# A change to a kernel

A Trainium2 kernel in raw Bass. Each change is traced through the code before it is run; then its result is given, and at the end why.

## The inputs

From the reference program:

~~~python
D_MODEL = 1024
BATCH = 1
SEQ = 256
DEPTH = 2
POOL_WINDOWS = (2, 4, 8, 16)
POOL_WIDTH = 512
POOL_GROUP = POOL_WIDTH // len(POOL_WINDOWS)
N_HEADS = 8
HEAD_DIM = 64
ATTN_WIDTH = N_HEADS * HEAD_DIM
MOBA_BLOCK = 256
MOBA_TOP_K = 3
Q_CHUNK = 64
ROPE_THETA = 10000.0
N_BRANCH = 2
IN_WIDTH = POOL_WIDTH + 3 * ATTN_WIDTH + N_BRANCH * D_MODEL
D_FF = 2816
EPS = 1e-6
NEG = -1e30
GRID_W = 64
NA_HEADS = 8
NA_HEAD_DIM = 64
NA_WIN_ROWS = 8
NA_WIN_COLS = 16
NA_W = NA_HEADS * NA_HEAD_DIM
RET_HEADS = 4
RET_QK_DIM = 128
RET_V_DIM = 256
RET_CHUNK = 128
RET_QK_W = RET_HEADS * RET_QK_DIM
RET_V_W = RET_HEADS * RET_V_DIM
ROPE_BASE = 10000.0
IN_SIZES = (NA_W, NA_W, NA_W, RET_QK_W, RET_QK_W, RET_V_W, RET_V_W, D_MODEL, D_MODEL)
IN_SPLITS = tuple(int(s) for s in np.cumsum(IN_SIZES)[:-1])
D_IN = int(sum(IN_SIZES))
CONV_W = 3
PLE_DIM = 256
LN_EPS = 1e-5
GN_EPS = 1e-6
DEEPNORM_ALPHA = (2.0 * DEPTH) ** 0.25
DEEPNORM_BETA = (8.0 * DEPTH) ** -0.25
def setup_inputs(seed=0):
    out = dict(first_inputs(seed))
    for name, value in second_inputs(seed + 1).items():
        if name != "x":
            out[name + "_2"] = value
    return out
def setup_inputs(seed=0):
    import zlib
    import numpy as np
    out = dict(_drawn_inputs(seed))
    spreads = {}
    factors = {'q_norm': 4.513,
     'k_norm': 4.336,
     'na_rpb_2': 59.161,
     'ret_decay_f_2': 24.512,
     'ret_decay_b_2': 24.624,
     'w_branch_a_2': 2.713,
     'conv_b_2': 8.0}
    for name, (base, spread) in spreads.items():
        noise = np.random.default_rng([zlib.crc32(name.encode()), seed]).standard_normal(out[name].shape)
        drawn = base * np.exp(spread * noise) if base else spread * noise
        out[name] = __import__('jax').numpy.asarray(drawn.astype(out[name].dtype))
    for name, factor in factors.items():
        out[name] = (out[name] * factor).astype(out[name].dtype)
    return out
~~~

## The kernel

This version passes the check below. Parts that the changes do not touch are left out, as marked.

~~~python
from contextlib import ExitStack
import numpy as np
import concourse.bass as bass
from concourse import mybir
F32 = mybir.dt.float32
F32R = mybir.dt.float32r
ACT = mybir.ActivationFunctionType
ALU = mybir.AluOpType
P = 128
T = 256
D = 1024
DT = D // P
TT = T // P
DEPTH = 2
# ... lines 15 to 17 left out
HALVES = HEADS // 2
WINDOWS = (2, 4, 8, 16)
POOL_EDGE = max(WINDOWS)
# ... lines 21 to 31 left out
TURN = (HEAD_DIM // 2, RET_QK // 2)
SLOTS = 3
CHUNK = 2048
FFN_CHUNKS = 3 * PAIRS
MIX1 = 24
MIX2 = 42
# ... lines 38 to 43 left out
FT = 2 * D_FF // P
C_G1, C_B1, C_G2, C_B2, C_TAP, C_CONVB = 0, 8, 16, 24, 32, 32 + 3 * FT
# ... lines 46 to 48 left out
K_IDENT, K_MEAN, K_HEAD = 0, P, 2 * P
# ... lines 50 to 57 left out
    def __init__(self, sem, hybrid, second=0, setup=0, between=0):
        self.sem = sem
        self.per = (hybrid, second)
        self.before = (setup, setup + DEPTH * hybrid + between)
class Place:
    def __init__(self, kind, layer):
        self.kind, self.layer = kind, layer
    def at(self, signal, n):
        return self.layer * signal.per[self.kind] + (signal.before[self.kind] + n)
    def uses(self, c, turn=0):
        return self.layer * USES[self.kind] + (self.kind * DEPTH * USES[0] + c // SLOTS) + turn
def ffn_walk(eng, c0, step):
    for n, (kind, i) in enumerate((("A", 0), ("B", 0), ("A", 1), ("B", 1), ("D", 0))):
        step(kind, i, c0 + n, 0)
    with eng.Fori(0, PAIRS - 3) as turn:
        for n, (kind, lag) in enumerate((("A", 0), ("B", 0), ("D", 1))):
            step(kind, turn + (2 - lag), c0 + 5 + n, turn)
    for n, (kind, lag) in enumerate((("A", 0), ("B", 0), ("D", 1))):
        step(kind, PAIRS - 1 - lag, c0 + FFN_CHUNKS - 4 + n, 0)
    step("D", PAIRS - 1, c0 + FFN_CHUNKS - 1, 0)
def hybrid_and_neighbourhood_kernel(nc, xT, stream, cols1, cols2, pool_w, pT, rpb, consts, out):
    ctx = ExitStack()
    with ctx:
# ... lines 81 to 84 left out
        def signal(name, hybrid, second=0, setup=0, between=0):
            return Signal(sem(name), hybrid, second, setup, between)
        raw = sb("raw", [P, SLOTS, CHUNK])
        w_hi = sb("w_hi", [P, SLOTS, CHUNK], F32R)
        w_lo = sb("w_lo", [P, SLOTS, CHUNK], F32R)
# ... lines 90 to 127 left out
        work = area0
# ... lines 129 to 147 left out
        ple_out = area3
        ple_gate = area1
# ... lines 150 to 155 left out
        banks = [ctx.enter_context(nc.psum_tensor(f"bank{b}", [P, 2, T], F32)) for b in range(4)]
        gate_two = ctx.enter_context(nc.psum_tensor("gate_two", [P, 2, 2, T], F32))
        up_two = ctx.enter_context(nc.psum_tensor("up_two", [P, 2, 2, T], F32))
# ... lines 159 to 162 left out
        def flat(ap):
            return ap.rearrange("p a t -> p (a t)")
# ... lines 165 to 171 left out
        mean_of = konst[:, K_MEAN:K_MEAN + P]
# ... lines 173 to 177 left out
        earlier = konst[:, K_DIST + TT * T:K_DIST + 2 * TT * T]
        window = konst[:, K_WIN:K_WIN + GRID_W]
        edge = konst[:, K_EDGE:CONSTS].rearrange("p (g t) -> p g t", g=len(WINDOWS))
        raw_full = [sem(f"raw_full{s}") for s in range(SLOTS)]
        hi_ready = [sem(f"hi_ready{s}") for s in range(SLOTS)]
        lo_ready = [sem(f"lo_ready{s}") for s in range(SLOTS)]
        w_used = [sem(f"w_used{s}") for s in range(SLOTS)]
# ... lines 185 to 216 left out
        up_left = signal("up_left", 0, PAIRS)
        up_taps = signal("up_taps", 0, PAIRS)
        prod_ready = signal("prod_ready", 2 * PAIRS, PAIRS)
# ... lines 220 to 226 stand in the diff
        qk_ms = signal("qk_ms", 4)
        qk_var_ready = signal("qk_var_ready", 4)
        qk_rs_ready = signal("qk_rs_ready", 4)
# ... lines 230 to 232 left out
        qk_turned = [signal(f"qk_turned{b}", *(2 * 16 * P // half for half in TURN)) for b in range(2)]
# ... lines 234 to 282 left out
        ple_mul = signal("ple_mul", 0, 4)
        base_ready = signal("base_ready", 0, 4)
        first_done = signal("first_done", 0, 1)
        z_ready = signal("z_ready", 0, 4)
        shift_ready = signal("shift_ready", 0, 2)
        x_shifted = signal("x_shifted", 0, 2 * (HALVES - 1))
# ... lines 289 to 300 stand in the diff
        ln_rstd = signal("ln_rstd", 0, 2)
        ln_scaled = signal("ln_scaled", 0, 2 * DT)
# ... lines 303 to 305 left out
        def _(sp):
            sp.dma_start(col1[:, :, :].rearrange("p l c -> p (l c)"), cols1).then_inc(col1_in, 16)
            for j in range(HALVES):
                sp.dma_start(raw[:, 0, piece(j)], stream[0][:, piece(j)]).then_inc((piece_full[0] + [raw_full[0]])[j], 16)
            for j in range(HALVES):
                sp.dma_start(raw[:, 1, piece(j)], stream[1][:, piece(j)]).then_inc((piece_full[1] + [raw_full[1]])[j], 16)
            sp.dma_start(raw[:, 2, :], stream[2]).then_inc(raw_full[2], 16)
            sp.dma_start(konst[:, 0:K_COS1], consts[:, 0:K_COS1]).then_inc(matrices_in, 16)
            for s in range(SLOTS):
                sp.wait_ge(lo_ready[s], 1)
                sp.dma_start(raw[:, s, :], stream[SLOTS + s]).then_inc(raw_full[s], 16)
            sp.dma_start(konst[:, K_COS1:CONSTS], consts[:, K_COS1:CONSTS]).then_inc(konst_in, 16)
            sp.dma_start(col2[:, :, :].rearrange("p l c -> p (l c)"), cols2).then_inc(col2_in, 16)
            with sp.Fori(2, STREAM // SLOTS) as n:
                for s in range(SLOTS):
                    sp.wait_ge(lo_ready[s], n)
                    sp.dma_start(raw[:, s, :], stream[bass.ds(n * SLOTS + s, 1)].rearrange("a p n -> (a p) n")
                                 ).then_inc(raw_full[s], 16)
            for j in range(HALVES):
                sp.wait_ge(x_new.sem, (2 * DEPTH - 1) * DT + 2 * j + 2)
                sp.dma_start(out[:, j * 2 * T:(j + 1) * 2 * T], flat(x[:, 2 * j:2 * j + 2, :])).then_inc(out_done, 16)
            sp.wait_ge(out_done, HALVES * 16)
        @block.gpsimd
        def _(pool):
# ... lines 330 to 341 left out
            def rest(out, whole, upper):
                return pool.tensor_tensor(out, whole, upper.bitcast(F32), ALU.subtract)
# ... lines 344 to 356 stand in the diff
                here = Place(0, layer)
                norm(here, 0)
                if layer == 0:
                    pool.wait_ge(raw_full[2], 32)
# ... lines 361 to 368 left out
                for k in range(len(WINDOWS)):
# ... lines 370 to 373 left out
                    pool.tensor_tensor(sums[k % 2][:, k:4, back:T], src[:, k:4, back:T], src[:, k:4, 0:T - back],
                                       ALU.add).then_inc(pool_step.sem, 1)
# ... lines 376 to 378 left out
                for b in range(2):
                    first = sums[b][:, b:4:2, 0:POOL_EDGE]
                    pool.tensor_tensor(first, first, edge[:, b:4:2, :], ALU.mult).then_inc(pool_step.sem, 1)
                pool.wait_ge(pool_step.sem, here.at(pool_step, 10))
                for g in range(len(WINDOWS)):
                    pool.tensor_tensor(sums[g % 2][:, g, :], sums[g % 2][:, g, :],
                                       small[:, 3 + g:4 + g].broadcast_to([P, T]), ALU.mult).then_inc(pool_step.sem, 1)
# ... lines 386 to 390 left out
            def load_tables(l, n):
# ... lines 392 to 397 left out
                pool.tensor_tensor(rows, rows, masks, ALU.add).then_inc(bias_ready.sem, 1)
            pool.wait_ge(pool_y.sem, DEPTH)
            load_tables(0, 1)
            for layer in range(DEPTH):
# ... lines 402 to 405 left out
                for h in range(RET_HEADS):
                    pool.tensor_tensor(decays[:, h, :], later, cur[:, C_LF + h:C_LF + h + 1].broadcast_to([P, TT * T]),
                                       ALU.mult).then_inc(dist_step.sem, 1)
                    pool.tensor_tensor(backward[:, h, :], earlier, cur[:, C_LB + h:C_LB + h + 1].broadcast_to([P, TT * T]),
                                       ALU.mult).then_inc(dist_step.sem, 1)
# ... lines 411 to 433 left out
        def _(act):
            def split_hi(s, uses):
                act.wait_ge(raw_full[s], (uses + 1) * 16)
                act.activation(w_hi[:, s, :], raw[:, s, :], ACT.Copy).then_inc(hi_ready[s], 1)
            def chunk_done(here, c, turn=0):
                act.wait_ge(w_used[c % SLOTS], here.uses(c, turn) + 1)
            def split_after(here, c, turn=0):
                split_hi(c % SLOTS, here.uses(c, turn) + 1)
# ... lines 442 to 444 left out
            def norm_input(here, n, gains, pairs):
                if n == 0:
                    act.wait_ge(col1_in, 16)
                for j in pairs:
                    act.wait_ge(x_ready.sem, here.at(x_ready, HALVES * (n - 1) + j + 1))
                    for k in (2 * j, 2 * j + 1):
                        act.activation(br_hi[:, k, :], x[:, k, :], ACT.Copy, scale=gains[:, k:k + 1]).then_inc(xg_hi.sem, 1)
# ... lines 452 to 463 left out
            def hidden_upper(here, n, place=hid_hi):
                act.wait_ge(prod_ready.sem, here.at(prod_ready, n + 1))
                act.activation(place[:, 0:2, :], hidden, ACT.Copy).then_inc(hid_hi_ready.sem, 1)
# ... lines 467 to 501 left out
            def turn_halves(here, n, two):
                half, place = TURN[here.kind], turned_places[here.kind][n % 2]
# ... lines 504 to 537 left out
            for layer in range(DEPTH):
# ... lines 539 to 544 left out
                for m in range(MIX1):
                    c = FFN_CHUNKS + m
                    chunk_done(here, c)
                    bank = banks[4 + m % 2]
                    if m < 4:
                        col = C_Q if m < 2 else C_K
                        act.activation(qk[:, 2 * m:2 * m + 2, :], bank[:, :, :], ACT.Copy, scale=cur[:, col:col + 1]
                                       ).then_inc(mix_evac.sem, 1)
                        if m >= 2:
                            act.wait_ge(qk_ms.sem, here.at(qk_ms, m - 1))
                        act.activation(qk_sq[:, m % 2, :], flat(bank[:, :, :]), ACT.Square).then_inc(qk_sq_ready.sem, 1)
                    elif m < 6:
# ... lines 557 to 561 left out
                        e.then_inc(mix_evac.sem, 1)
                    if m in (1, 2, 4, 5):
                        p = m - 1 if m < 3 else m - 2
                        act.wait_ge(mix_evac.sem, here.at(mix_evac, p + 1))
# ... lines 566 to 627 left out
            for layer in range(DEPTH):
# ... lines 629 to 631 left out
                def variance(n):
                    act.wait_ge(var_ready.sem, here.at(var_ready, n + 1))
                    act.activation(ms[:, :], banks[7][:, 0, 0:TT], ACT.Identity, bias=eps5).then_inc(ln_var.sem, 1)
# ... lines 635 to 644 left out
                def shifted_squares(n, pairs):
                    if n == 1:
                        act.wait_ge(x_new.sem, here.at(x_new, DT))
                    for j in pairs:
                        act.wait_ge(c_ready.sem, here.at(c_ready, HALVES * n + j + 1))
                        act.activation(work[:, 2 * j:2 * j + 2, :], x[:, 2 * j:2 * j + 2, :], ACT.Square
                                       ).then_inc(c_sq.sem, 1)
                def offset_square(n):
                    act.wait_ge(offset_ready.sem, here.at(offset_ready, n + 1))
                    act.activation(offset_sq[:, :], banks[6][:, 1, :], ACT.Square).then_inc(offset_squared.sem, 1)
                for m in range(MIX2):
# ... lines 656 to 662 stand in the diff
                    elif m < 6:
                        act.activation(v_tok[:, :, (m - 4) * T:(m - 3) * T], bank[:, :, :], ACT.Copy
                                       ).then_inc(mix_evac.sem, 1)
                    elif m < 10:
                        two = ret_qk[:, 2 * (m - 6):2 * (m - 5), :]
                        act.activation(two, bank[:, :, :], ACT.Copy).then_inc(mix_evac.sem, 1)
                        if m == 6:
                            act.wait_ge(dist_ready.sem, here.at(dist_ready, RET_HEADS))
                        act.wait_ge(mix_evac.sem, here.at(mix_evac, m + 1))
                        turn_halves(here, m - 6, two)
                    elif m < 14:
                        if m == 13:
                            act.wait_ge(qk_ready.sem, here.at(qk_ready, 4))
                        act.activation(ret_v[:, :, (m - 10) * T:(m - 9) * T], bank[:, :, :], ACT.Copy
                                       ).then_inc(mix_evac.sem, 1)
                    elif m < 18:
                        if m == 14:
                            act.wait_ge(max_ready.sem, here.at(max_ready, HEADS))
                        act.activation(silu_g[:, 2 * (m - 14):2 * (m - 13), :], bank[:, :, :], ACT.Silu
                                       ).then_inc(mix_evac.sem, 1)
                    elif m < 22 or 24 <= m < 28:
# ... lines 684 to 686 left out
                        act.activation(gates2[:, 2 * j:2 * j + 2, :], bank[:, :, :], ACT.Sigmoid).then_inc(mix_evac.sem, 1)
                    elif m >= 38:
                        j = m - 38
                        if m >= 40:
                            act.wait_ge(ple_mul.sem, here.at(ple_mul, j - 1))
                        act.activation(ple_gate[:, j % 2, :], flat(bank[:, :, :]), ACT.Sigmoid).then_inc(mix_evac.sem, 1)
# ... lines 693 to 708 left out
                    if m == 24:
                        act.wait_ge(ple_in_sem, (layer + 1) * 16)
                        act.activation(ple_hi[:, :, :], ple_in[:, :, :], ACT.Copy).then_inc(ple_split_hi.sem, 1)
                    if 28 <= m < 31:
                        split_after(here, m)
                        merged_upper(here, merged2, br_hi, m - 28)
                    elif m == 31:
                        merged_upper(here, merged2, br_hi, m - 28)
                        split_after(here, m)
                    elif m == 33:
                        split_after(here, m)
                        shifted_squares(0, (0, 1))
# ... lines 721 to 742 stand in the diff
                def step(kind, i, c, turn):
                    final = c == CHUNKS[1] - 1
                    if c < CHUNKS[1] - 2:
                        chunk_done(here, c, turn)
                    if kind == "A":
                        lower_half(up_gate, gate_two).then_inc(gate_part.sem, 1)
                        act.wait_ge(gate_sum.sem, here.at(gate_sum, i + 1))
                        for a in range(2):
                            mid = cur[:, bass.ds(i * 2 + (C_TAP + FT + a), 1)]
                            add = cur[:, bass.ds(i * 2 + (C_CONVB + a), 1)]
                            e = act.activation(glu_a[:, a, :], up_gate[:, a, :], ACT.Identity, bias=add, scale=mid)
                        e.then_inc(gate_act.sem, 1)
                    if kind == "B":
                        if c == MIX2 + 1:
                            act.wait_ge(ple_mul.sem, here.at(ple_mul, 3))
# ... lines 758 to 763 left out
                        for a in range(2):
                            mid = cur[:, bass.ds(i * 2 + (C_TAP + FT + FT // 2 + a), 1)]
                            add = cur[:, bass.ds(i * 2 + (C_CONVB + FT // 2 + a), 1)]
# ... lines 767 to 794 left out
        def _(dve):
            def split_lo(s, uses):
                dve.wait_ge(hi_ready[s], uses + 1)
                dve.tensor_tensor(w_lo[:, s, :], raw[:, s, :], w_hi[:, s, :].bitcast(F32), ALU.subtract
                                  ).then_inc(lo_ready[s], 1)
            def chunk_done(here, c, turn=0):
                dve.wait_ge(w_used[c % SLOTS], here.uses(c, turn) + 1)
            def split_after(here, c, turn=0):
                split_lo(c % SLOTS, here.uses(c, turn) + 1)
# ... lines 804 to 811 left out
            def sum_squares(here, n):
                first = squares_of[n][:, 0:2, :]
                for j in range(1, HALVES):
# ... lines 815 to 817 left out
                    dve.tensor_tensor(first, first, squares_of[n][:, 2 * j:2 * j + 2, :], ALU.add).then_inc(sq_sum.sem, 1)
# ... lines 819 to 832 left out
            def ffn(here, c0, f, n_next, next_gains):
                final = c0 + FFN_CHUNKS - 1
                def scaled_gate(i):
                    dve.wait_ge(gate_sum.sem, here.at(gate_sum, i + (f * PAIRS + 1)))
                    dve.tensor_tensor(glu_a, glu_a, factors, ALU.mult).then_inc(gate_scaled.sem, 1)
                def scaled_up(i):
                    dve.wait_ge(up_sum.sem, here.at(up_sum, i + (f * PAIRS + 1)))
                    dve.tensor_tensor(glu_b, glu_b, factors, ALU.mult).then_inc(up_scaled.sem, 1)
                def product(i):
                    dve.wait_ge(up_scaled.sem, here.at(up_scaled, i + (f * PAIRS + 1)))
                    dve.wait_ge(gate_act.sem, here.at(gate_act, i + (f * PAIRS + 1)))
                    dve.tensor_tensor(hidden, glu_a, glu_b, ALU.mult).then_inc(prod_ready.sem, 1)
                def step(kind, i, c, turn):
# ... lines 846 to 874 left out
                    elif c == final:
                        for j in range(HALVES):
# ... lines 877 to 880 left out
                            two = x[:, 2 * j:2 * j + 2, :]
# ... lines 882 to 929 left out
            def split_lo_piece(s, j):
                dve.wait_ge(*((piece_hi[s], j + 1) if j < HALVES - 1 else (hi_ready[s], 1)))
                dve.tensor_tensor(w_lo[:, s, piece(j)], raw[:, s, piece(j)], w_hi[:, s, piece(j)].bitcast(F32), ALU.subtract
                                  ).then_inc(by_piece(lo_ready, s, piece_lo[s])[j], 1)
# ... lines 934 to 940 left out
            for layer in range(DEPTH):
# ... lines 942 to 944 left out
                for m in range(MIX1):
# ... lines 946 to 954 left out
                    if 6 <= m < 16:
                        branch, j = (m - 8) // HALVES, (m - 8) % HALVES
                        out = u[:, 2 * (m - 6):2 * (m - 5), :] if m < 8 else gates1[branch][:, 2 * j:2 * j + 2, :]
                        dve.tensor_tensor(out, banks[4 + m % 2][:, :, :], factors, ALU.mult).then_inc(mix_scaled.sem, 1)
# ... lines 959 to 963 left out
                    if 3 <= m < 7:
                        p = m - 3
                        two = qk[:, 2 * p:2 * p + 2, :]
                        turn_pairs(here, p, two, K_COS1, K_SIN1)
                        if p >= 2:
                            dve.wait_ge(qk_ready.sem, here.at(qk_ready, p + 1))
                            dve.wait_ge(k_spread.sem, here.at(k_spread, p - 1))
                            dve.tensor_tensor(two, two, banks[p][:, :, :], ALU.mult).then_inc(k_normed.sem, 1)
# ... lines 972 to 1008 left out
                    if m >= 20:
                        j = m - 20
                        two = x[:, 2 * j:2 * j + 2, :]
                        dve.tensor_tensor(two, two, banks[j][:, :, :], ALU.add).then_inc(x_ready.sem, 1)
# ... lines 1013 to 1024 left out
            dve.tensor_tensor(last[:, :, 0:RET_HEADS], steps[3][:, :, 0:RET_HEADS], steps[2][:, :, 0:RET_HEADS],
                              ALU.subtract).then_inc(decay_step, 1)
            dve.tensor_tensor(last[:, :, RET_HEADS:], steps[2][:, :, RET_HEADS:], steps[3][:, :, RET_HEADS:],
                              ALU.subtract).then_inc(decay_step, 1)
            dve.wait_ge(decay_step, 3)
            for layer in range(DEPTH):
# ... lines 1031 to 1041 left out
                def first_shifted(n):
                    dve.wait_ge(shift_ready.sem, here.at(shift_ready, n + 1))
                    dve.wait_ge(z_ready.sem, here.at(z_ready, 2 * n + 2))
                    dve.tensor_tensor(x[:, 0:2, :], x[:, 0:2, :], away, ALU.add).then_inc(c_ready.sem, 1)
                def input_shifted(n, j):
                    two = x[:, 2 * j:2 * j + 2, :]
                    if n == 0:
                        e = dve.scalar_tensor_tensor(out=two, in0=two, scalar=ALPHA, in1=away, op0=ALU.mult, op1=ALU.add)
                    else:
                        e = dve.tensor_tensor(two, two, away, ALU.add)
                    e.then_inc(x_shifted.sem, 1)
                def pair_shifted(n, j):
# ... lines 1054 to 1072 stand in the diff
                    for j in range(HALVES):
                        two = x[:, 2 * j:2 * j + 2, :]
                        dve.tensor_tensor(two, two, offset, ALU.subtract).then_inc(centred.sem, 1)
                def layer_norm(n, col, col_b, lower=True):
                    def shifted_lower(k):
                        dve.wait_ge(xs_hi.sem, here.at(xs_hi, DT * n + k + 1))
                        dve.scalar_tensor_tensor(out=br_lo[:, k, :], in0=work[:, k, :],
                                                 scalar=cur[:, col_b + k:col_b + k + 1],
                                                 in1=br_hi[:, k, :].bitcast(F32), op0=ALU.add, op1=ALU.subtract
                                                 ).then_inc(xs_ready.sem, 1)
                    dve.wait_ge(ln_rstd.sem, here.at(ln_rstd, n + 1))
                    for k in range(DT):
                        if k % 2 == 0:
                            dve.wait_ge(centred.sem, here.at(centred, HALVES * n + k // 2 + 1))
                        dve.scalar_tensor_tensor(out=work[:, k, :], in0=x[:, k, :], scalar=cur[:, col + k:col + k + 1],
                                                 in1=rstd_ln, op0=ALU.mult, op1=ALU.mult
                                                 ).then_inc(ln_scaled.sem, 1)
                        if lower and k >= 3:
                            shifted_lower(k - 3)
                    if lower:
                        for k in range(DT - 3, DT):
                            shifted_lower(k)
                for m in range(MIX2):
# ... lines 1096 to 1114 left out
                    if 0 <= m - 18 < RET_HEADS:
# ... lines 1116 to 1118 left out
                        dve.tensor_tensor(gated, gated, banks[6][:, :, :], ALU.mult).then_inc(ret_y.sem, 1)
# ... lines 1120 to 1140 left out
                    if m in (22, 23):
                        for a in range(2):
                            f = 4 * (m - 22) + 2 * a
                            if a == 0:
                                dve.wait_ge(mix_evac.sem, here.at(mix_evac, 22))
# ... lines 1146 to 1148 left out
                    if 28 <= m < 32:
# ... lines 1150 to 1152 left out
                        dve.wait_ge(mix_evac.sem, here.at(mix_evac, 26))
                        dve.tensor_tensor(part, part, banks[j % 2][:, :, :], ALU.mult).then_inc(branch_evac.sem, 1)
# ... lines 1155 to 1164 left out
                    elif m == 33:
                        first_shifted(0)
                        for j in range(1, HALVES):
                            input_shifted(0, j)
# ... lines 1169 to 1183 stand in the diff
                    if m >= 8 and m % 2 == 0 and (m - 8) // 2 < HALVES:
                        attention_lower(here, (m - 8) // 2)
# ... lines 1186 to 1193 stand in the diff
                    elif not 0 <= m - 16 < RET_HEADS:
                        split_after(here, m)
                def taps(out, bank, i, first, left, done, n):
                    for a in range(2):
                        w = cur[:, bass.ds(i * 2 + (first + a), 1)]
                        e = dve.scalar_tensor_tensor(out=out[:, a, 1:T], in0=bank[:, a, 0:T - 1], scalar=w,
                                                     in1=out[:, a, 1:T], op0=ALU.mult, op1=ALU.add)
                    e.then_inc(left.sem, 1)
                    dve.wait_ge(left.sem, here.at(left, n))
                    for a in range(2):
                        w = cur[:, bass.ds(i * 2 + (first + 2 * FT + a), 1)]
# ... lines 1205 to 1207 left out
                def step(kind, i, c, turn):
# ... lines 1209 to 1217 left out
                    if kind == "B":
# ... lines 1219 to 1231 left out
                        dve.tensor_tensor(hidden, glu_a, glu_b, ALU.mult).then_inc(prod_ready.sem, 1)
# ... lines 1233 to 1240 left out
                    elif final:
# ... lines 1242 to 1249 left out
                        first_shifted(1)
                        dve.wait_ge(acc_done.sem, here.at(acc_done, 2))
                        pair_shifted(1, 1)
# ... lines 1253 to 1268 stand in the diff
                pe.wait_ge(lo_ready[c % SLOTS], here.uses(c, turn) + 1)
            def product(out, whi, wlo, xhi, xlo, start, stop):
                pe.matmul(out, whi, xlo, start=start, stop=False, skip_group_check=True)
                pe.matmul(out, wlo, xhi, start=False, stop=False, skip_group_check=True)
                return pe.matmul(out, whi, xhi, start=False, stop=stop, skip_group_check=True)
            def features(c, outs, hi, lo, tiles, k_first=None, fresh=True, stop=True, tile_done=None):
                s, width = c % SLOTS, len(outs) * P
                def one(f, k):
                    at = k * width + f * P
                    return product(outs[f], w_hi[:, s, at:at + P], w_lo[:, s, at:at + P], hi[:, k, :], lo[:, k, :],
# ... lines 1279 to 1291 left out
            def halves(c, pair, parts, k_first=lambda k: None):
                s = c % SLOTS
                for k in range(DT):
                    k_first(k)
                    for f in range(2):
                        at = k * 2 * P + f * P
                        pe.matmul(pair[:, f, :, :], w_hi[:, s, at:at + P], parts[:, :, k, :], start=k == 0, stop=False,
                                  skip_group_check=True)
# ... lines 1300 to 1302 left out
            def two(bank):
# ... lines 1304 to 1332 left out
            def ffn_final(here, c, f):
                s = c % SLOTS
                for t in range(DT) if here.kind == 0 else (0, 2, 1, 3, 4, 5, 6, 7):
                    for k in range(2):
                        at = k * D + t * P
                        e = product(acc[t], w_hi[:, s, at:at + P], w_lo[:, s, at:at + P], att_hi[:, k, :],
# ... lines 1339 to 1346 left out
            def ffn(here, c0, f, start, parts):
                def step(kind, i, c, turn):
# ... lines 1349 to 1354 stand in the diff
                        else:
                            features(c, acc, hid_hi, hid_lo, 2, fresh=c == c0 + 4, stop=False)
                    elif not (c0 <= c < c0 + 3 and start(c)):
# ... lines 1358 to 1361 left out
                        if here.kind == 1 and c == c0 + FFN_CHUNKS - 3:
                            features(c, two(banks[6]), br_hi, br_lo, DT)
# ... lines 1364 to 1388 left out
            def weigh_values(here, j, keys):
# ... lines 1390 to 1393 left out
                for k in range(TT):
                    n = P * sum(k * P < keys[a] for a in range(TT))
                    for half in range(2):
                        rows = slice(HEAD_DIM * half, HEAD_DIM * (half + 1))
                        h = 2 * j + half
                        e = pe.matmul(banks[7][rows, j % 2, T - n:T], v_tok[:, k, h * HEAD_DIM:(h + 1) * HEAD_DIM],
                                      flat(softT[:, half, :, :])[:, at:at + n], start=k == 0, stop=k == TT - 1,
                                      skip_group_check=True)
# ... lines 1402 to 1407 left out
            for layer in range(DEPTH):
# ... lines 1409 to 1413 left out
                def norm_start(n, c0):
# ... lines 1415 to 1418 left out
                    def first_pieces(c):
                        def wait(k):
                            if c == c0:
                                unscaled(n)(k)
                            if k % 2 == 0:
                                pe.wait_ge(*((piece_lo[c], k // 2 + 1) if k // 2 < HALVES - 1 else (lo_ready[c], 1)))
# ... lines 1425 to 1443 left out
                for m in range(MIX1):
                    c = FFN_CHUNKS + m
                    bank = banks[4 + m % 2]
                    take(here, c)
                    if 2 <= m < 8:
                        pe.wait_ge(mix_evac.sem, here.at(mix_evac, m - 1))
# ... lines 1450 to 1467 left out
                    elif m == 20:
                        features(c, two(banks[m - 20]), in_hi, in_lo, DT, k_first=lambda k: pe.wait_ge(
# ... lines 1470 to 1491 left out
                    if m == 10:
                        pe.wait_ge(pool_d.sem, here.at(pool_d, 4))
                        pe.wait_ge(pool_w_ready.sem, here.at(pool_w_ready, 1))
                        for g in range(4):
                            e = pe.matmul(banks[g // 2][:, g % 2, :], pool_cur[:, g * P:(g + 1) * P], sums[g % 2][:, g, :],
                                          start=True, stop=True, skip_group_check=True)
# ... lines 1498 to 1504 left out
                        scores(here, (m - 7) // 2, CAUSAL_KEYS)
                ffn(here, FFN_CHUNKS + MIX1, 1, norm_start(2, FFN_CHUNKS + MIX1), br_parts)
# ... lines 1507 to 1523 stand in the diff
                                      start=f == 0 and a == 0, stop=False, skip_group_check=True)
                    pe.wait_ge(offset_squared.sem, here.at(offset_squared, n + 1))
                    for a in range(TT):
                        e = pe.matmul(banks[7][:, 0, a:a + 1], offset_sq[:, a * P:(a + 1) * P], minus_part,
                                      start=False, stop=True, skip_group_check=True)
                    e.then_inc(var_ready.sem, 1)
# ... lines 1530 to 1532 left out
                def settled(n):
                    def wait(k):
                        if n < 0:
                            pe.wait_ge(xg_ready.sem, xg_ready.before[1] - DT + k + 1)
# ... lines 1537 to 1543 stand in the diff
                    elif m == 22:
                        pe.wait_ge(ret_o.sem, here.at(ret_o, RET_HEADS))
                    elif m in (24, 25):
                        pe.wait_ge(mix_evac.sem, here.at(mix_evac, m - 3))
# ... lines 1548 to 1550 left out
                    elif m in (26, 27):
                        pe.wait_ge(mix_evac.sem, here.at(mix_evac, m - 3))
                    elif m in (30, 31, 32):
                        pe.wait_ge(branch_evac.sem, here.at(branch_evac, m - 27))
# ... lines 1555 to 1562 stand in the diff
                        tokens(m, bank, br_hi, br_lo)
                    elif m in (22, 23):
                        at = 2 * (m - 22)
                        if m == 22:
                            pe.wait_ge(att_ready.sem, here.at(att_ready, HALVES))
                        features(m, two(banks[at]) + two(banks[at + 1]), att_hi, att_lo, HALVES)
                    elif 28 <= m < 32:
                        features(m, two(banks[m % 2]), in_hi, in_lo, DT)
                    elif 32 <= m < 36:
                        features(m, two(banks[m - 32]), br_hi, br_lo, DT, k_first=None if m > 32 else lambda k: pe.wait_ge(
# ... lines 1573 to 1590 left out
                    if m % 2 == 1 and 0 <= (m - 5) // 2 < HALVES:
                        pe.wait_ge(mix_evac.sem, here.at(mix_evac, 4))
# ... lines 1593 to 1602 left out
                    if 0 <= m - 16 < RET_HEADS:
# ... lines 1604 to 1607 left out
                        for a in range(TT):
                            for k in range(TT):
                                e = pe.matmul(banks[h % 2][:, a, :], softT[:, h % 2, k, a * P:(a + 1) * P],
                                              ret_v[:, k, h * RET_V:(h + 1) * RET_V], start=k == 0, stop=k == TT - 1,
                                              skip_group_check=True)
                        e.then_inc(ret_pv.sem, 1)
                    if 0 <= m - 18 < RET_HEADS:
# ... lines 1615 to 1618 left out
                        for f in range(2):
                            for a in range(TT):
                                e = pe.transpose(banks[6][:, f, a * P:(a + 1) * P], soft[:, h % 2, a, f * P:(f + 1) * P], ident)
# ... lines 1622 to 1628 stand in the diff
                offset(1)
                variance(1)
                ln_factor(1)
# ... lines 1632 to 1640 left out
    for half, cos, sin in ((TURN[0], K_COS1, K_SIN1), (TURN[1], K_COS2, K_SIN2)):
# ... lines 1642 to 1672 left out
        at = i * T + (D_FF if kind == "B" else 0)
# ... lines 1674 to 1678 left out
def _columns(w, n, first=0):
    return [_tile(w, slice(None), slice(first + i * T, first + (i + 1) * T)) for i in range(n)]
def _stream(a):
# ... lines 1682 to 1690 left out
    for l in range(DEPTH):
# ... lines 1692 to 1696 left out
        for i in range(2):
            half = np.zeros((P, CHUNK), np.float32)
# ... lines 1699 to 1744 left out
~~~

## The check

Each version is built for the chip and then run in the instruction-level simulator with its race detector on. The run must end, and the outputs must be finite and agree with the reference within bounds. A version can fail by a data race, a semaphore race, a deadlock, NaN or inf, wrong values, a read of memory that it has not written, or a refusal by the build. The simulator fills memory that was never written with NaN and refuses most reads of bytes that still belong to an earlier tile.

## Change 1, to the kernel above

~~~diff
--- before.py
+++ after.py
@@ -220,7 +220,7 @@
         hid_hi_ready = signal("hid_hi_ready", 2 * PAIRS, PAIRS)
         hid_ready = signal("hid_ready", 2 * PAIRS, PAIRS)
         acc_done = signal("acc_done", 2 * (HALVES - 1), HALVES - 1)
-        mix_evac = signal("mix_evac", 6, 32)
+        mix_evac = signal("mix_evac", 6, 30)
         mix_scaled = signal("mix_scaled", 10)
         branch_evac = signal("branch_evac", 2, 6)
         qk_sq_ready = signal("qk_sq_ready", 4)
@@ -289,12 +289,12 @@
         c_ready = signal("c_ready", 0, 2 * HALVES)
         c_sq = signal("c_sq", 0, 2 * HALVES)
         c_sum1 = signal("c_sum1", 0, 2)
-        c_sum2 = signal("c_sum2", 0, 2)
-        csq_sum1 = signal("csq_sum1", 0, 2)
-        csq_sum2 = signal("csq_sum2", 0, 4)
+        c_sum2 = signal("c_sum2", 0, 1)
+        csq_sum = signal("csq_sum", 0, 2 * (HALVES - 1))
         offset_ready = signal("offset_ready", 0, 2)
         offset_squared = signal("offset_squared", 0, 2)
         centred = signal("centred", 0, 2 * HALVES)
+        half_hi = signal("half_hi", 0, 1)
         var_ready = signal("var_ready", 0, 2)
         ln_var = signal("ln_var", 0, 2)
         ln_rs = signal("ln_rs", 0, 2)
@@ -344,13 +344,11 @@
             def norm(here, n):
                 pool.wait_ge(ms_ready.sem, here.at(ms_ready, n + 1))
                 power(rs[:, :], ms[:, :]).then_inc(rs_ready.sem, 1)
-            def first_sums(here, n):
+            def first_sum(here, n):
                 pool.wait_ge(c_ready.sem, here.at(c_ready, HALVES * n + 2))
                 pool.tensor_tensor(c_sums, x[:, 0:2, :], x[:, 2:4, :], ALU.add).then_inc(c_sum1.sem, 1)
-                pool.wait_ge(c_sq.sem, here.at(c_sq, HALVES * n + 2))
-                pool.tensor_tensor(work[:, 0:2, :], work[:, 0:2, :], work[:, 2:4, :], ALU.add).then_inc(csq_sum1.sem, 1)
             def layer_norm(here, n):
-                first_sums(here, n)
+                first_sum(here, n)
                 pool.wait_ge(ln_var.sem, here.at(ln_var, n + 1))
                 power(rs[:, :], ms[:, :]).then_inc(ln_rs.sem, 1)
             for layer in range(DEPTH):
@@ -656,7 +654,7 @@
                     chunk_done(here, m)
                     if m == 0 and layer:
                         act.wait_ge(x_new.sem, here.at(x_new, 0))
-                    bank = banks[4 + m % 2 if m < 38 else m - 34]
+                    bank = banks[4 + m % 2 if m < 38 else m % 2]
                     if m < 4:
                         act.activation(qk[:, 2 * m:2 * m + 2, :], bank[:, :, :], ACT.Copy,
                                        scale=HEAD_DIM ** -0.5 if m < 2 else 1.0).then_inc(mix_evac.sem, 1)
@@ -721,22 +719,20 @@
                     elif m in (34, 35):
                         if m == 34:
                             split_after(here, m)
+                        if m == 35:
+                            s, half = m % SLOTS, CHUNK // 2
+                            act.wait_ge(raw_full[s], (here.uses(m) + 2) * 16)
+                            act.activation(w_hi[:, s, 0:half], raw[:, s, 0:half], ACT.Copy).then_inc(half_hi.sem, 1)
                         shifted_squares(0, (m - 32,))
                         if m == 35:
-                            split_after(here, m)
+                            act.activation(w_hi[:, s, half:CHUNK], raw[:, s, half:CHUNK], ACT.Copy).then_inc(hi_ready[s], 1)
                             offset_square(0)
                     elif m == 36:
+                        variance(0)
                         split_after(here, m)
-                        for a in range(2):
-                            e = act.activation(ple_out[:, 2 * a:2 * a + 2, :], banks[4 + a][:, :, :], ACT.Copy)
-                        e.then_inc(mix_evac.sem, 1)
-                        variance(0)
                         shifted_upper(0, C_B1)
                     elif m == 37:
                         split_after(here, m)
-                        for a in range(2):
-                            e = act.activation(ple_out[:, 4 + 2 * a:6 + 2 * a, :], banks[2 + a][:, :, :], ACT.Copy)
-                        e.then_inc(mix_evac.sem, 1)
                         shifted(0, C_B1)
                     elif not 0 <= m - 18 < RET_HEADS:
                         split_after(here, m)
@@ -1054,19 +1050,17 @@
                     two = x[:, 2 * j:2 * j + 2, :]
                     dve.wait_ge(x_shifted.sem, here.at(x_shifted, (HALVES - 1) * n + j))
                     dve.tensor_tensor(two, two, banks[j][:, :, :], ALU.add).then_inc(c_ready.sem, 1)
-                def shifted_sum(n):
-                    dve.wait_ge(c_sum1.sem, here.at(c_sum1, n + 1))
-                    dve.wait_ge(c_ready.sem, here.at(c_ready, HALVES * n + 3))
+                def shifted_sum():
+                    dve.wait_ge(c_sum1.sem, here.at(c_sum1, 1))
+                    dve.wait_ge(c_ready.sem, here.at(c_ready, 3))
                     dve.tensor_tensor(c_sums, c_sums, x[:, 4:6, :], ALU.add).then_inc(c_sum2.sem, 1)
-                def square_sums(n):
+                def square_sums(n, pairs):
                     first = work[:, 0:2, :]
-                    for j in (2, 3):
-                        if j == 2:
-                            dve.wait_ge(csq_sum1.sem, here.at(csq_sum1, n + 1))
-                        else:
-                            dve.wait_ge(csq_sum2.sem, here.at(csq_sum2, 2 * n + 1))
+                    for j in pairs:
+                        if j >= 2:
+                            dve.wait_ge(csq_sum.sem, here.at(csq_sum, (HALVES - 1) * n + j - 1))
                         dve.wait_ge(c_sq.sem, here.at(c_sq, HALVES * n + j + 1))
-                        dve.tensor_tensor(first, first, work[:, 2 * j:2 * j + 2, :], ALU.add).then_inc(csq_sum2.sem, 1)
+                        dve.tensor_tensor(first, first, work[:, 2 * j:2 * j + 2, :], ALU.add).then_inc(csq_sum.sem, 1)
                 def centre(n):
                     offset = banks[6][:, 1:2, :].broadcast_to([P, 2, T])
                     dve.wait_ge(offset_squared.sem, here.at(offset_squared, n + 1))
@@ -1169,15 +1163,17 @@
                         pair_shifted(0, 1)
                     elif m == 34:
                         pair_shifted(0, 2)
-                        shifted_sum(0)
+                        shifted_sum()
+                        square_sums(0, (1,))
                     elif m == 35:
                         pair_shifted(0, 3)
-                        square_sums(0)
+                        square_sums(0, (2, 3))
                     if m >= 38:
                         j = m - 38
                         two = ple_out[:, 2 * j:2 * j + 2, :]
-                        dve.wait_ge(mix_evac.sem, here.at(mix_evac, 29 + j))
-                        dve.tensor_tensor(flat(two), flat(two), ple_gate[:, j % 2, :], ALU.mult).then_inc(ple_mul.sem, 1)
+                        dve.wait_ge(mix_evac.sem, here.at(mix_evac, 27 + j))
+                        dve.tensor_tensor(flat(two), flat(banks[(4, 5, 2, 3)[j]][:, :, :]), ple_gate[:, j % 2, :], ALU.mult
+                                          ).then_inc(ple_mul.sem, 1)
                         dve.wait_ge(ple_mul.sem, here.at(ple_mul, j + 1))
                         dve.scalar_tensor_tensor(out=x[:, 2 * j:2 * j + 2, :], in0=x[:, 2 * j:2 * j + 2, :], scalar=ALPHA,
                                                  in1=two, op0=ALU.mult, op1=ALU.add).then_inc(base_ready.sem, 1)
@@ -1186,8 +1182,14 @@
                     if 0 <= m - 5 < HEADS:
                         softmax_weights(here, m - 5, ALL_KEYS)
                     if m == 35:
+                        s, half = m % SLOTS, CHUNK // 2
+                        dve.wait_ge(half_hi.sem, here.at(half_hi, 1))
+                        dve.tensor_tensor(w_lo[:, s, 0:half], raw[:, s, 0:half], w_hi[:, s, 0:half].bitcast(F32),
+                                          ALU.subtract)
                         centre(0)
-                        split_after(here, m)
+                        dve.wait_ge(hi_ready[s], here.uses(m) + 2)
+                        dve.tensor_tensor(w_lo[:, s, half:CHUNK], raw[:, s, half:CHUNK], w_hi[:, s, half:CHUNK].bitcast(F32),
+                                          ALU.subtract).then_inc(lo_ready[s], 1)
                     elif m == 36:
                         layer_norm(0, C_G1, C_B1)
                         split_after(here, m)
@@ -1253,16 +1255,15 @@
                         input_shifted(1, 3)
                         dve.wait_ge(acc_done.sem, here.at(acc_done, 3))
                         pair_shifted(1, 2)
-                        shifted_sum(1)
                         chunk_done(here, c)
                         pair_shifted(1, 3)
-                        square_sums(1)
+                        square_sums(1, (1, 2, 3))
                 ffn_walk(dve, MIX2, step)
                 centre(1)
+                layer_norm(1, C_G2, C_B2, layer < DEPTH - 1)
                 if layer < DEPTH - 1:
                     chunk_done(here, CHUNKS[1] - 2)
                     split_after(here, CHUNKS[1] - 2)
-                layer_norm(1, C_G2, C_B2, layer < DEPTH - 1)
         @block.tensor
         def _(pe):
             def take(here, c, turn=0):
@@ -1349,6 +1350,8 @@
                     if not (here.kind == 0 and here.layer == 0 and f == 0 and c in (0, 1)):
                         take(here, c, turn)
                     if kind == "D":
+                        if here.kind == 1 and c == c0 + 4:
+                            pe.wait_ge(ple_mul.sem, here.at(ple_mul, 4))
                         pe.wait_ge(hid_ready.sem, here.at(hid_ready, i + (f * PAIRS + 1)))
                         if c == c0 + FFN_CHUNKS - 1:
                             ffn_final(here, c, f)
@@ -1507,17 +1510,26 @@
             for layer in range(DEPTH):
                 here = Place(1, layer)
                 def offset(n):
-                    pe.wait_ge(c_sum2.sem, here.at(c_sum2, n + 1))
+                    if n == 0:
+                        pe.wait_ge(c_sum2.sem, here.at(c_sum2, 1))
+                    else:
+                        pe.wait_ge(c_sum1.sem, here.at(c_sum1, 2))
+                        pe.wait_ge(x_shifted.sem, here.at(x_shifted, 2 * (HALVES - 1)))
                     for f in range(2):
                         pe.matmul(banks[6][:, 1, :], mean_of, c_sums[:, f, :], start=f == 0, stop=False,
                                   skip_group_check=True)
+                    if n == 1:
+                        pe.wait_ge(c_ready.sem, here.at(c_ready, HALVES + 3))
+                        for f in range(2):
+                            pe.matmul(banks[6][:, 1, :], mean_of, x[:, DT - 4 + f, :], start=False, stop=False,
+                                      skip_group_check=True)
                     pe.wait_ge(c_ready.sem, here.at(c_ready, HALVES * (n + 1)))
                     for f in range(2):
                         e = pe.matmul(banks[6][:, 1, :], mean_of, x[:, DT - 2 + f, :], start=False, stop=f == 1,
                                       skip_group_check=True)
                     e.then_inc(offset_ready.sem, 1)
                 def variance(n):
-                    pe.wait_ge(csq_sum2.sem, here.at(csq_sum2, 2 * n + 2))
+                    pe.wait_ge(csq_sum.sem, here.at(csq_sum, (HALVES - 1) * (n + 1)))
                     for f in range(2):
                         for a in range(TT):
                             pe.matmul(banks[7][:, 0, a:a + 1], work[:, f, a * P:(a + 1) * P], mean_of[:, 0:1],
@@ -1537,7 +1549,7 @@
                         pe.wait_ge(xs_ready.sem, here.at(xs_ready, DT * n + k + 1))
                     return wait
                 for m in range(MIX2):
-                    bank = banks[4 + m % 2 if m < 38 else m - 34]
+                    bank = banks[4 + m % 2 if m < 38 else m % 2]
                     take(here, m)
                     if 2 <= m < 22:
                         pe.wait_ge(mix_evac.sem, here.at(mix_evac, m - 1))
@@ -1555,8 +1567,8 @@
                     elif m == 36:
                         pe.wait_ge(mix_evac.sem, here.at(mix_evac, 26))
                         pe.wait_ge(ple_split.sem, here.at(ple_split, 1))
-                    elif m in (38, 39):
-                        pe.wait_ge(mix_evac.sem, here.at(mix_evac, 27))
+                    elif m in (40, 41):
+                        pe.wait_ge(mix_evac.sem, here.at(mix_evac, m - 13))
                     if m == 0:
                         features(m, two(bank), br_hi, br_lo, DT, k_first=settled(-1))
                     elif m in (4, 5) or 10 <= m < 14:
@@ -1622,7 +1634,8 @@
                         e.then_inc(ret_turned.sem, 1)
                 def up_start(c):
                     if c < MIX2 + 2:
-                        pe.wait_ge(mix_evac.sem, here.at(mix_evac, 30 if c == MIX2 else 32))
+                        if c == MIX2:
+                            pe.wait_ge(ple_mul.sem, here.at(ple_mul, 2))
                         halves(c, gate_two if c == MIX2 else up_two, br_parts)
                     return c < MIX2 + 2
                 ffn(here, MIX2, 0, up_start, br_parts)
~~~

### Trace

1. Hunks in order.
 - `mix_evac` goes from 32 to 30 per second-kind layer. `c_sum2` becomes 1. `csq_sum1` and `csq_sum2` become `csq_sum` with 6. `half_hi` is new with 1.
 - Pool: `first_sum` no longer adds the squares in `work`.
 - ACT: gate chunks 38..41 read banks 0,1,0,1 instead of 4..7. At m=35 the split of slot 2 is cut in halves. At m=36 and 37 the copies to `ple_out` go, and `variance(0)` moves ahead of `split_after`.
 - DVE: `shifted_sum` serves n=0 only, and `square_sums` takes pairs. The PLE product reads banks 4,5,2,3. The m=35 lower split is halved around `centre(0)`. `layer_norm(1)` precedes the split of `CHUNKS[1] - 2`.
 - PE: `ple_mul` 4 before the first "D"; `offset(1)` takes x tiles 4 and 5 directly; new waits for m=40,41; `up_start` waits on `ple_mul` 2.

2. `mix_evac` by count. m=0..21 give 22 and m=24..27 give 4, so 26. The old code added 27 at m=36, 28 at m=37 and 29..32 at m=38..41. The new code gives 27..30 at m=38..41, total 30. DVE waits `27 + j`: j=0 is m=38, j=3 is m=41. PE at m=40 waits 27 and at m=41 waits 28, the evacuations of banks 0 and 1. In layer 1 `at` adds 30, consistent with the declaration.

3. Could gate chunks 38 and 39 overwrite banks 0 and 1 while someone reads them? Their former contents are chunks 32 and 33. `pair_shifted(0, 1)` reads bank 1, and `first_shifted(0)` follows `z_ready` at 2. PE itself waits `c_ready` at 4 in `offset(0)`. The call of `offset(0)` is in left-out lines, but `centre(0)` at DVE m=35 needs it, and that precedes the second half of the split of chunk 38. `take(here, 38)` waits on that `lo_ready`. So PE m=38 is behind every reader, bank 0's z step included.

4. Do banks 4,5,2,3 hold the PLE projection until DVE reads it? The removed ACT copies read 4,5 after `chunk_done` 36 and 2,3 after `chunk_done` 37, so PE fills them there. DVE product j waits on an evacuation that ACT makes after `chunk_done` of 38+j. The Trainium skill's TensorE page says matmuls start and complete in program order, so both projections have landed.
 Next writers: `gate_two` at c=MIX2 (taking the two-bank tensor as banks 4,5; the alias line is left out) waits `ple_mul` 2, which covers j=0,1. "D" at c0+4=46 writes `acc`, banks 0..3, and waits `ple_mul` 4, which covers banks 2,3 and, through `mix_evac` 30, ACT's gate reads of banks 0,1. `up_two` at MIX2+1 lost its wait of 32, but the gates no longer use banks 6,7. Old m=40 and m=41 wrote those banks with no evacuation wait of their own, so LN readers were already behind what PE had passed by then.
 The product has one PSUM input and one SBUF input, fp32, writing SBUF: legal for VectorE.

5. Did the removed ACT copies carry an order that is now missing? DVE reads `x` at m=38 after ACT's `shifted(0, C_B1)` at m=37. The wait for 27 is met by ACT's m=38 activation, later in ACT's FIFO, so x is written. `ple_out` is now written later than before by DVE and read after `ple_mul` at j+1; its life only shrinks at the front.

6. The halved split at m=35, s=35%3=2. ACT waits `(here.uses(m) + 2) * 16`, equal to `split_hi` with uses+1. ACT's `chunk_done(here, m)` stands at the top of the trip, so PE has left `w_hi` slot 2. `half_hi` increments once per layer and DVE waits `at(half_hi, 1)` = layer+1. The second half increments `hi_ready[2]` once; DVE waits uses+2, as `split_lo` did.
 The first DVE half has no increment. Is it covered by `lo_ready`? It is followed on DVE by `centre(0)` and the second half, which carries the increment. The Trainium skill's TensorE page calls the DVE queue strict FIFO, and `taps` already hangs two instructions on the last one's `left`. No DVE instruction reads `w_lo` in between, so the stale same-engine read described for VectorE does not arise. PE and SP both wait on the later `lo_ready`.

7. Deadlock at m=34..36? DVE m=34 waits `c_sum1` 1 (Pool, needs `c_ready` 2 from m=33) and `c_sq` 2 (ACT m=33). DVE m=35 waits `c_sq` 3 and 4; ACT makes these at m=34 and, after the half split, m=35. The half split needs only raw data. `centre(0)` needs `offset_squared` from ACT after its second half. ACT m=36 now waits `var_ready` before splitting chunk 39. PE's `variance(0)` must come before gate use of the normalised input, and DVE already put the lower split of 39 behind `layer_norm(0)`. No cycle is formed.

8. `csq_sum`: n=0 gives 1 at m=34, 2 and 3 at m=35; n=1 gives 4,5,6. For j=2 the wait is 3n+1, for j=3 it is 3n+2; `variance` waits 3 and 6. For j=1 the wait `c_sq` 4n+2 covers pairs 0 and 1, since ACT runs in order. DVE writes work[0:2] while ACT may write work[4:6]: disjoint.

9. `offset(1)`. Pool's `c_sum1` reaches 2 with pairs 0 and 1. Then come x tiles 4,5 after `c_ready` 7 (`pair_shifted(1, 2)`) and tiles 6,7 after 8. All eight tiles are summed once, with `start` only on the first and `stop` on the last. Dropping `c_sum2` also drops its guard for DVE reads of `away`, whose place is left out. If it lies in bank 6, is PE early? `x_shifted` 6 stands before the first matmul, after `input_shifted(1, 3)`, and `c_sum1` 2 implies `first_shifted(1)`. Every reader named is done. For c_sums reuse, Pool's n=1 write follows `c_ready` 6, after DVE's `acc_done` waits on PE, long after `offset(0)`.

10. End of layer: `layer_norm(1)` waits on `ln_rstd` and, per k, `xs_hi`; these come from PE, Pool and ACT and need no lower split of next layer's chunk 1. SP stalls only at chunk 4, in chunk 1's slot, which nothing in this norm needs. ACT's matching lines are left out, but its upper split needs raw data and `w_used` only.

11. Weighing. Counts, values and orders close. The riskiest new access is DVE reading banks 2 and 3 so late, closed by `pe.wait_ge(ple_mul.sem, here.at(ple_mul, 4))` before the first "D". Remaining doubt lies in left-out lines, such as where `ln_factor` writes. The forecast is a pass.

Verdict before the run: it passes the check (chance of passing: 86 in 100).

### Result

The version passed the check. It also gave the right result on a Trainium2 chip.

## Why change 1 passed

A near version failed with a data race:

~~~text
PsumBankConflict: PSUM bank conflict (core 0): PE WRITE(up_two) and the earlier DVE READ(up_two) both use PSUM bank 6, partitions 0-31, and nothing orders them: the earlier instruction is DVE instruction #1197 and engine PE is only synchronized with DVE instructions through #1196.
Prior Instruction I-4007 : DVE TensorTensor out=[dt.float32@x_set+1536:[[2048, 128], [1, 512]]] in=[dt.float32@x_set+1536:[[2048, 128], [1, 512]], dt.float32@up_two_set:[[1024, 128], [0, 2], [1, 256]]] op=AluOpType.add  update:S[x_shifted]++1
[cut]
~~~

From that version to this one:

~~~diff
--- before.py
+++ after.py
@@ -1515,4 +1515,5 @@
                     else:
                         pe.wait_ge(c_sum1.sem, here.at(c_sum1, 2))
+                        pe.wait_ge(x_shifted.sem, here.at(x_shifted, 2 * (HALVES - 1)))
                     for f in range(2):
                         pe.matmul(banks[6][:, 1, :], mean_of, c_sums[:, f, :], start=f == 0, stop=False,
~~~

The easiest place to break was `offset(1)`. Before the change, PE waited there for `c_sum2`, which DVE raised in `shifted_sum(1)`, after `input_shifted(1, 3)` and `pair_shifted(1, 2)`. The change removes that call and starts on `c_sum1` at 2. Pool gives that once `c_ready` reaches 6, at `pair_shifted(1, 1)`, and the next DVE instruction is `input_shifted(1, 3)`.

The near version has only that wait. Its message fits exactly. PE is ordered through DVE #1196, and #1197 is the add on `x_set+1536`, which is 6 × 256, so tiles 6 and 7, with `update:S[x_shifted]++1`. Its second input is `up_two_set`, so `away` lies in bank 6, which `banks[6][:, 1, :]` shares. The writer is likely the first `mean_of` matmul of `offset(1)`; the message names only PE WRITE(up_two).

This version adds `pe.wait_ge(x_shifted.sem, here.at(x_shifted, 2 * (HALVES - 1)))`. The value is 6 per layer, and the last of the six increments is #1197's kind of instruction. The deciding rule is in the message and the skill's PSUM page: two engines on one bank and quadrant must be ordered, even at different columns.

The trace in hindsight. The forecast was right. Step 9 decided it: it asked whether `away` lies in bank 6 and closed the case with `x_shifted` at 6 before the first matmul. The message settles that doubt, since `up_two_set` is the operand and bank 6 the conflict. Recounted: `mix_evac` 22 + 4 + 4 = 30, `csq_sum` 3 per norm, `x_shifted` 6 per layer. Left-out lines or inference carry part of step 4 (the alias of `gate_two`, the earlier readers of banks 6 and 7), step 7 (where PE runs `variance(0)`) and step 10 (ACT's end of layer); the pass supports these for the simulated run. Step 11 ranked the late reads of banks 2 and 3 as riskiest; the near run shows bank 6 was at least as exposed.

To carry over. When a change swaps a PE wait for one met earlier on DVE's queue, list the DVE instructions between the two increments and check each one's PSUM operands against the bank that PE then writes, broadcast inputs and other columns of the bank included.
